# A change to a kernel

A Trainium2 kernel in raw Bass. Each change is traced through the code before it is run; then its result is given, and at the end why.

## The inputs

From the reference program:

~~~python
D_MODEL = 1024
BATCH = 1
SEQ = 512
DEPTH = 1
CHUNK = 64
Q_BLOCK = 128
EPS = 1e-6
D_MIX = D_MODEL
M_HEADS = 4
M_WIDTH = D_MIX // 2
M_HEAD_DIM = M_WIDTH // M_HEADS
CONV_WIDTH = 4
A_HEADS = 4
A_WIDTH = D_MIX - M_WIDTH
A_HEAD_DIM = A_WIDTH // A_HEADS
A_QK_DIM = A_HEAD_DIM // 2
IN_SIZES = (2 * M_WIDTH, M_WIDTH, M_WIDTH, M_HEADS, M_HEADS, A_WIDTH, A_WIDTH, A_WIDTH)
IN_COLS = sum(IN_SIZES)
IN_SPLITS = tuple(int(s) for s in np.cumsum(IN_SIZES)[:-1])
N_GROUPS = 4
EXPERTS_PER_GROUP = 8
N_EXPERTS = N_GROUPS * EXPERTS_PER_GROUP
TOP_K = 2
D_EXPERT = D_MODEL // 2
MOE_BLOCK = 256
PLE_DIM = 256
MIX_WIDTH = D_MODEL
POOL_WIDTH = MIX_WIDTH // 2
POOL_WINDOWS = (2, 4, 8, 16)
N_POOL_GROUPS = len(POOL_WINDOWS)
POOL_GROUP = POOL_WIDTH // N_POOL_GROUPS
HEAD_DIM = 64
ATTN_WIDTH = MIX_WIDTH - POOL_WIDTH
N_Q_HEADS = ATTN_WIDTH // HEAD_DIM
N_KV_HEADS = 2
GQA_GROUP = N_Q_HEADS // N_KV_HEADS
KV_WIDTH = N_KV_HEADS * HEAD_DIM
WINDOW = 128
BLOCK = 128
def setup_inputs(seed=0):
    out = dict(first_inputs(seed))
    for name, value in second_inputs(seed + 1).items():
        if name != "x":
            out[name + "_2"] = value
    return out
def setup_inputs(seed=0):
    import zlib
    import numpy as np
    out = dict(_drawn_inputs(seed))
    spreads = {}
    factors = {'norm1_w': 2.843,
     'b_igate': 64.0,
     'conv_b': 4.494,
     'm_norm_w': 3.349,
     'q_norm_w': 5.755,
     'k_norm_w': 4.75,
     'lambda_q1': 5.272,
     'a_norm_w': 3.881,
     'norm2_w': 3.847,
     'b_group': 6.177,
     'b_expert': 4.472,
     'attn_sinks_2': 200.0,
     'ln1_b_2': 2.889,
     'ln2_b_2': 3.154,
     'b_ple_gate_2': 8.0}
    for name, (base, spread) in spreads.items():
        noise = np.random.default_rng([zlib.crc32(name.encode()), seed]).standard_normal(out[name].shape)
        drawn = base * np.exp(spread * noise) if base else spread * noise
        out[name] = __import__('jax').numpy.asarray(drawn.astype(out[name].dtype))
    for name, factor in factors.items():
        out[name] = (out[name] * factor).astype(out[name].dtype)
    return out
~~~

## The kernel

This version passes the check below. Parts that the changes do not touch are left out, as marked.

~~~python
from contextlib import ExitStack
import numpy as np
import concourse.bass as bass
from concourse import mybir
F32 = mybir.dt.float32
BF16 = mybir.dt.bfloat16
F32R = mybir.dt.float32r
I32 = mybir.dt.int32
ALU = mybir.AluOpType
ACT = mybir.ActivationFunctionType
AX = mybir.AxisListType.X
P = 128
T = 512
D = 1024
TT = T // P
DT = D // P
RING = 6
UNIT = 4096
NEG = -1e30
EPS = 1e-6
LN_EPS = 1e-5
HEADS = 4
HD = 128
QK = 64
LAMBDA_INIT = 0.8 - 0.6
NE = 32
NG = 4
EG = NE // NG
FT = 4
BLK = 64
PER_EXPERT_MAX = -(-T // BLK)
BLOCKS_MAX = 2 * T // BLK + NE
BLOCKS_HELD = BLOCKS_MAX + PER_EXPERT_MAX + 2
NO_ROW = 2 * T
W2_HEADS = 8
PAIRS = W2_HEADS // 2
WINDOW = 128
POOL_STEP = 3
FFT = 4 * D // P
POOL_WINDOWS = (2, 4, 8, 16)
ALPHA = 2.0 ** 0.25
# ... lines 42 to 48 stand in the diff
FF_UNITS = [f"{u}{4 * h + n}" for h in range(2) for u in ("up", "down") for n in range(4)]
SPLIT_2 = FF_UNITS + ["gate0", "gate1"]
UNITS_2 = ["q2", "kv2", "pool2", "mix0", "mix1"] + FF_UNITS + ["gate0", "gate1", "ple"]
DMAS_OF = {"q2": 8, "mix0": 3, "mix1": 3}
SECOND = len(UNITS_1) + 3 * NE
RAW_SLOTS = (2, 3, 4)
HI_SLOTS = (0, 1)
X_SLOT = 5
SPLIT_1 = UNITS_1[:7]
ROOTS = ([("n1", t) for t in range(TT)] + [("aq", t) for t in range(TT)]
         + [("ak", t) for t in range(TT)]
         + [(k, t) for k in ("fd", "fm") for t in range(TT)] + [("n2", t) for t in range(TT)]
         + [("l1", t) for t in range(TT)] + [("l2", t) for t in range(TT)])
PARTS = [(0, 0, UNIT // 2), (0, UNIT // 2, 3 * UNIT // 4), (0, 3 * UNIT // 4, UNIT),
         (1, 0, UNIT // 2), (1, UNIT // 2, UNIT), (2, 0, UNIT // 2), (2, UNIT // 2, UNIT)]
ITEMS = [(i, h, kind) for kind in "dm" for i in range(TT) for h in range(HEADS)]
N_D = len(ITEMS) // 2
S_BANKS, AT_BANK, O_BANKS, FILL_BANK = ((2, 3), (4, 5)), 6, (7, 1), 0
FILL_1 = [(u, n) for u in ("av", "mv", "mo") for n in range(TT)]
NORMED = [(u, n) for u in ("aq", "ak") for n in range(TT)]
def build(nc, A, out):
    ctx = ExitStack()
    def sb(name, shape, dt=F32):
        return ctx.enter_context(nc.sbuf_tensor(name, shape, dt))
    def sem(name):
        return ctx.enter_context(nc.semaphore(name))
    with ctx:
        base = -(-nc.sbuf_base // 32) * 32
        ring = sb("ring", [P, RING, UNIT])
        X = sb("X", [P, TT, D])
        HT = sb("HT", [P, DT, T])
        M = sb("M", [P, 17920])
        def as_r(name, a, *shape):
            return nc.alloc_sbuf_tensor_at(name, [P] + list(shape), F32R, offset=base + 4 * a)
        HT_AT = RING * UNIT + TT * D
# ... lines 84 to 90 left out
        headsel = sb("headsel", [HEADS, HEADS, P])
        wrow = sb("wrow", [HEADS, T])
# ... lines 93 to 97 left out
        st = sb("st", [P, 96])
        cols = sb("cols", [P, 2, TT, HEADS])
        rg = sb("rg", [HEADS, 12])
        lamc = sb("lamc", [P, 4])
        wts = sb("wts", [P, 2, TT])
        dest = sb("dest", [P, 2, TT], I32)
        slot_at = sb("slot_at", [P, 2, 2, TT], I32)
        tab = sb("tab", [1, 2, NE + 1], I32)
        idx = sb("idx", [BLK, 2, 1], I32)
        sink = sb("sink", [P, W2_HEADS])
        bn = sb("bn", [P, 2, 6])
        inv16 = sb("inv16", [P, 16])
        def m(a, *shape):
            v = M[:, a:a + int(np.prod(shape))]
            if len(shape) == 2:
                v = v.rearrange("p (a b) -> p a b", a=shape[0])
            if len(shape) == 3:
                v = v.rearrange("p (a b c) -> p a b c", a=shape[0], b=shape[1])
            return v
        MV, MO = m(0, TT, 512), m(2048, TT, 512)
        QA, KA, AV = m(4096, HEADS, T), m(6144, HEADS, T), m(8192, TT, 512)
        MIXA = m(10240, HEADS, T)
        JUNK3 = m(2048, D)
        JUNK2 = m(0, 2, D)
        PROWS = m(12288, P)[0:N_PARAMS]
        EE = m(12288, 2, 512)
        AD, ATD = (m(13312, 512), m(15360, 512)), m(13824, 512)
        DD, AM, ATM = m(14336, 512), (m(14848, 512), m(13824, 512)), m(15360, 512)
        ND, SQD, NM, SQM = m(15872, 512), m(16384, 512), m(16896, 512), m(17408, 512)
        RI, RF, RT, RB, RR, RM, REM = (m(14336 + 512 * k, T)[0:HEADS] for k in range(7))
        GTOK = m(13312, TT, 8)
        LAMIN = m(13376, 4, QK)[0:1]
        LAMP = m(13632, 2 * QK)[0:1]
        IOS, ROWV = m(10112, BLK).bitcast(I32), m(10176, 2 * TT)
        POS1H, BLK1H, BLKV = m(10240, 2 * TT, BLK), m(10752, 2 * TT, BLOCKS_HELD), m(11264, 2 * TT, BLOCKS_HELD)
# ... lines 133 to 139 stand in the diff
        UPPER, ONESB = m(15872, P // 2).bitcast(BF16), m(15936, P // 2).bitcast(BF16)
        LG = m(8704, TT, NG + NE)
        OHG, D4, EXPG = m(8848, TT, NG), m(8864, TT, NG), m(8880, TT, NG)
        E8, C8, H8, OH1, OH2 = (m(8896 + 32 * k, TT, EG) for k in range(5))
        T32, O1, O2 = (m(9056 + 128 * k, TT, NG, EG) for k in range(3))
        OHS = m(9440, TT * NE // 2).bitcast(BF16).rearrange("p (t e) -> p t e", t=TT)
        NB, BEF, ROOM = m(9568, NE), m(9600, NE), m(8896 + 32, NE)
        TH = m(9632, NE * (PER_EXPERT_MAX - 1))
        IOG, IO8 = m(9856, TT * NG), m(9872, TT * EG)
        IOG4, IO88 = m(9856, TT, NG), m(9872, TT, EG)
        RS = m(9904, 8, TT)
        P2, DM = m(9936, TT), m(9940, TT)
        RANK = m(9952, TT + 1, NE)
        XG, GAIN2 = m(0, D)[0:BLK], m(8576, D)
        XTS = as_r("XTS", M_AT + 1536, DT, 2, BLK)
# ... lines 155 to 167 stand in the diff
        SC2 = m(14336, 3, 2 * 2 * P).rearrange("p n (a k) -> p n a k", a=2)
        PT2 = m(15872, 2, 512)
        ATS = [as_r(f"ats{k}", M_AT + 8192 * k, FFT // 2, T) for k in range(2)]
        SQR = m(16384, 2, T)
        split_hi = [ring_r[k] for k in HI_SLOTS]
        HTS = [v[:, :].rearrange("p (k t) -> p k t", k=DT) for v in (ring_r[X_SLOT], HI[0])]
        LNB1, LNG1 = m(0, D), m(16384, D)
        WP2 = m(16896, 4, P)
        LNG2, LNB2, BG = (HT[:, 2 * k:2 * k + 2, :].rearrange("p a b -> p (a b)") for k in range(3))
        PIN = HT[:, 6:8, :].rearrange("p a b -> p (a b)").rearrange("p (t c) -> p t c", t=TT)
        PET = m(16384, 2, T)
        H5S = [as_r(f"h5s{k}", M_AT + a, DT, T) for k, a in enumerate((0, 8192))]
        GT = m(4096, 2, 512)
        OUT2 = m(12288, TT, D)
        ps = ctx.enter_context(nc.psum_tensor("ps", [P, 8, 512], F32))
        h_rows = nc.dram_tensor("h_rows", [T, D], F32, kind="Internal").ap()
        results = nc.dram_tensor("results", [NO_ROW, D], F32, kind="Internal").ap()
        full = [sem(f"bank_full{b}") for b in range(8)]
        empty = [sem(f"bank_empty{b}") for b in range(8)]
        slot_in = [sem(f"slot_in{s}") for s in range(RING)]
        unit_used = sem("unit_used")
        x_in = [sem(f"x_in{t}") for t in range(TT)]
        small_in = sem("small_in")
        wgates_in = sem("wgates_in")
        sink_in = sem("sink_in")
        router_in = sem("router_in")
        gain2_in = sem("gain2_in")
        consts = sem("consts")
        sumsq = sem("sumsq")
        ms_ready = sem("ms_ready")
        root_done = sem("root_done")
        xn_ready = sem("xn_ready")
# ... lines 200 to 218 left out
        oh_ready = sem("oh_ready")
# ... lines 220 to 244 left out
        y_left = sem("y_left")
# ... lines 246 to 248 left out
        consts2 = sem("consts2")
        bias2 = sem("bias2")
# ... lines 251 to 284 left out
        def filled(eng, key):
            eng.wait_ge(full[turn[key][0]], turn[key][1] + 1)
            return ps[:, turn[key][0], :]
        def leave(ins, key):
            ins.then_inc(empty[turn[key][0]], 1)
        def left(eng, key):
            eng.wait_ge(empty[turn[key][0]], turn[key][1] + 1)
        place, slot_total = {}, [0] * RING
        for n, u in enumerate(UNITS_1):
# ... lines 294 to 297 left out
        slot_total = [c + 16 * NE // 2 for c in slot_total]
        before_in_slot = {}
        last_in_slot = {}
        for n, u in enumerate(UNITS_2):
# ... lines 302 to 318 left out
        def each_expert(eng, work):
# ... lines 320 to 326 left out
            with eng.Fori(0, NE // 2 - 1) as ii:
                for odd in range(2):
                    one(2 * ii + odd, odd, True)
            one(NE - 2, 0, True)
            one(NE - 1, 1, False)
# ... lines 332 to 344 left out
        def _(pe):
# ... lines 346 to 373 left out
            def project(u, n, key, channel_major, parts=(0, 1), bank=None):
# ... lines 375 to 383 left out
                for i, (wp, xp) in enumerate(((0, 0), (1, 0), (0, 1))):
# ... lines 385 to 396 left out
            for n in range(4):
                project("mq", n, ("mq", n), True)
                if n == 0:
                    left(pe, "gates")
                    for g, bank in ((0, 4), (1, 5)):
                        o = open_turn(pe, ("grow", g), bank)
                        for t in range(TT):
                            ins = pe.transpose(o[0:HEADS, t * P:(t + 1) * P],
                                               GTOK[:, t, g * HEADS:(g + 1) * HEADS], ident[:, :])
# ... lines 406 to 410 left out
            for g, src in ((0, RR), (1, REM)):
                for t in range(TT):
                    ins = pe.transpose(o[:, (g * TT + t) * HEADS:(g * TT + t + 1) * HEADS],
                                       src[:, t * P:(t + 1) * P], ident[0:HEADS, 0:HEADS])
            fill_turn(ins, "gcols")
            def normed_turn(k):
                left(pe, NORMED[k])
                transposes(("T",) + NORMED[k], 6 + k % 2, (ND, NM)[k % 2], HEADS)
            for k, (u, n) in enumerate(NORMED):
# ... lines 420 to 422 left out
            def scores(n):
# ... lines 424 to 436 left out
                else:
# ... lines 438 to 446 left out
                    fill_turn(pe.matmul(o[:, 0:W], QKM[:, h, i * P:W], QKM[:, HEADS + h, 0:W],
                                        start=True, stop=True), ("S", n, 1))
            def out_piece(c, t, k0, k1, bank):
                w = unit(pe, f"out{c}").rearrange("p (k c) -> p k c", k=DT)
                key = ("o", c, t)
                if k0 == 0:
                    if c == 0:
                        left(pe, ("F", t, "d"))
                        left(pe, ("F", t, "m"))
                    open_turn(pe, key, bank)
                for k in range(k0, k1):
                    a = HT[:, k, t * P:(t + 1) * P] if k < HEADS else MIXA[:, k - HEADS, t * P:(t + 1) * P]
# ... lines 459 to 476 left out
            def outputs(n):
# ... lines 478 to 491 left out
                if h == HEADS - 1:
                    fill_turn(ins, ("O", i, kind))
            def final_d(i):
                left(pe, ("O", i, "d"))
                transposes(("F", i, "d"), AT_BANK, ND, HEADS)
            def final_m(i):
                pe.wait_ge(fin_ready, i + 1)
                transposes(("F", i, "m"), AT_BANK, NM, HEADS)
# ... lines 500 to 513 left out
            E = NG + NE
            def turn_h(t):
                for c in range(2):
                    pe.wait_ge(hn_ready, t + 1 + (c if t == TT - 1 else 0))
                    transposes(("h2", t, c), 2 + (2 * t + c) % 4, HN[:, t, c * 512:(c + 1) * 512], 4)
# ... lines 519 to 540 left out
            pe.wait_ge(oh_ready, 1)
            o = open_turn(pe, "rank", 6)
            for t in range(TT + 1):
                for j in range(min(t + 1, TT)):
                    ins = pe.matmul(o[:, t * NE:(t + 1) * NE], UPPER if j == t else ONESB,
                                    OHS[:, j, :], start=(j == 0), stop=(j == min(t, TT - 1)))
            fill_turn(ins, "rank")
            pe.wait_ge(slots_hot, 1)
            o = open_turn(pe, "slots", 7)
            for j in range(2 * TT):
                ins = pe.matmul(o[0:BLK, 0:BLOCKS_HELD], POS1H[:, j, :], BLKV[:, j, :], start=(j == 0), stop=(j == 2 * TT - 1))
            fill_turn(ins, "slots")
            def turn_rows(g):
                until(pe, rows_in, g * 16 + 16)
                for k in range(DT):
                    ins = pe.transpose(ps[:, 6, k * BLK:(k + 1) * BLK], XG[:, k * P:(k + 1) * P], ident[0:BLK, 0:BLK])
                ins.then_inc(xt_full, 1)
            def expert_block(e, g, odd, last, ahead):
# ... lines 559 to 566 left out
                def summed(u):
                    until(pe, gu_out, g * 2 + (u + 1))
                    for f in range(FT):
                        bank = 7 if u == 1 and f >= 2 else 2 + u
                        ins = pe.matmul(ps[:, bank, f * BLK:(f + 1) * BLK], GUS[:, u, f * P:(f + 1) * P],
                                        SUM2[:, 0:BLK], start=True, stop=True)
# ... lines 573 to 583 left out
                until(pe, y_left, g * 2 + 1)
# ... lines 585 to 587 left out
                for pair in range(2):
                    until(pe, hid_hi, g * 2 + (pair + 1))
                    for c in range(2):
                        for f in (2 * pair, 2 * pair + 1):
                            ins = pe.matmul(ps[0:BLK, 4 + c, :], HIDS[:, 0, f, :], w_rest[:, f, c * 512:(c + 1) * 512],
# ... lines 593 to 595 left out
                for c in range(2):
                    for a in range(2):
                        for f in range(FT):
                            ins = pe.matmul(ps[0:BLK, 4 + c, :], HIDS[:, a, f, :], w_top[:, f, c * 512:(c + 1) * 512],
# ... lines 600 to 602 left out
            pe.wait_ge(consts2, N_CONSTS2)
# ... lines 604 to 662 left out
            def outputs2(n):
# ... lines 664 to 667 left out
                if j == 0:
                    open_turn(pe, ("O2", i), 7)
# ... lines 670 to 676 left out
                if j == PAIRS - 1:
                    fill_turn(ins, ("O2", i))
# ... lines 679 to 697 left out
            left(pe, ("O2", 3))
# ... lines 699 to 718 left out
            for j, u in enumerate(FF_UNITS):
# ... lines 720 to 722 left out
                if u[:-1] == "up":
# ... lines 724 to 726 left out
                    for f in range(4):
                        key = ("up", 4 * n + f)
                        o = open_turn(pe, key, f)
                        for i, (a, b) in enumerate(((0, 0), (1, 0), (0, 1))):
# ... lines 731 to 748 left out
                def products(t, c):
                    for i, (a, b) in enumerate(((0, 0), (1, 0), (0, 1))):
# ... lines 751 to 770 left out
            wl = unit(pe, "ple")[:, 0:2 * D].rearrange("p (k c) -> p k c", k=2)
            for c in range(2):
# ... lines 773 to 776 left out
                for t in range(TT):
# ... lines 778 to 783 left out
                    for i, (a, b) in enumerate(((0, 0), (0, 1), (1, 0))):
# ... lines 785 to 798 left out
        def _(sp):
            W1, W2, RT_ = A["w_in"][0], A["w_in_2"][0], None
            cols_of = {"mq": C_MQ, "mk": C_MK, "mo": C_MO, "aq": C_AQ, "ak": C_AK, "av": C_AV, "mv": C_MV}
            def load(u):
# ... lines 803 to 813 left out
                elif u == "q2":
                    for h in range(W2_HEADS):
# ... lines 816 to 833 left out
                elif u == "ple":
                    put(dst[:, 0:2 * D].rearrange("p (k c) -> p k c", k=2),
# ... lines 836 to 857 left out
            for k, nm in enumerate(("lambda_q1", "lambda_k1", "lambda_q2", "lambda_k2")):
# ... lines 859 to 861 left out
            sp.dma_start(sink[:, :], A["attn_sinks_2"].to_broadcast([P, W2_HEADS])).then_inc(sink_in, 16)
            for n, u in enumerate(UNITS_1):
# ... lines 864 to 876 left out
            with sp.Fori(1, NE // 2) as ii:
                for odd in range(2):
                    for k, (s, dst, src) in enumerate(load_expert(2 * ii + odd, odd)):
                        freed(2 * ii + (odd - 2), k)
                        sp.dma_start(dst, src).then_inc(slot_in[s], 16)
            for n, u in enumerate(UNITS_2):
                if n < RING:
                    if n == 3:
                        sp.wait_ge(yg_in[TT - 1], 32)
                    freed(NE - 2 + n // 3, n % 3)
# ... lines 887 to 898 left out
        def _(pool):
# ... lines 900 to 902 left out
                made[0] += 1
                if wait:
                    pool.wait_ge(consts, made[0])
            def select(t, pattern, base, mult, op, fill, wait=False):
                const(pool.affine_select(out=t, in_=t, pattern=pattern, base=base, channel_multiplier=mult,
                                         compare_op=op, fill=fill), wait)
            const(pool.memset(ident[:, :], 0.0))
            const(pool.memset(identb[:, :], 0.0))
            const(pool.memset(maskc[:, :], 0.0))
            const(pool.memset(headsel[:, :, :], 0.0))
            const(pool.memset(maskk[:, :], 0.0))
            const(pool.memset(ones[:, :], 1.0))
            const(pool.memset(half[:, :], -0.5))
            const(pool.memset(idx[:, 1, :], NO_ROW))
            const(pool.memset(tab[:, 0, 0:1], 0))
            const(pool.iota(inv16[:, :], [[1, 16]], base=1, channel_multiplier=0,
                            allow_small_or_imprecise_dtypes=True), True)
            select(ident[:, :], [[-1, P]], 0, 1, ALU.not_equal, 1.0)
            select(identb[:, :], [[-1, P]], 0, 1, ALU.not_equal, 1.0)
            select(maskc[:, :], [[-1, P]], 0, 1, ALU.is_ge, NEG)
            select(headsel[:, :, :], [[-1, HEADS], [0, P]], 0, 1, ALU.not_equal, 1.0)
            const(pool.memset(maskk[0:QK, QK:P], NEG))
            assert made[0] == N_CONSTS
            def roots(names, width):
                for nm in names:
                    r = root(*nm)
                    pool.wait_ge(ms_ready, r + 1)
                    pool.tensor_tensor(rsv[:, r, 0:width], msv[:, r, 0:width], half[:, 0:width],
                                       ALU.pow).then_inc(root_done, 1)
            roots([("n1", t) for t in range(TT)], 1)
            roots([(u, t) for u in ("aq", "ak") for t in range(TT)], 8)
            roots([("fd", t) for t in range(TT)], HEADS)
# ... lines 935 to 941 stand in the diff
            pool.iota(TH, [[0, NE], [BLK, PER_EXPERT_MAX - 1]], base=BLK, channel_multiplier=0,
                      allow_small_or_imprecise_dtypes=True).then_inc(consts2, 1)
            pool.iota(IOS, [[1, BLK]], base=0, channel_multiplier=0).then_inc(consts2, 1)
            pool.iota(ROWV, [[P, 2 * TT]], base=-NO_ROW, channel_multiplier=1,
                      allow_small_or_imprecise_dtypes=True).then_inc(consts2, 1)
# ... lines 947 to 972 stand in the diff
                pool.tensor_copy(idx[:, k, :], ids[:, bass.ds(g, 1), k]).then_inc(idx_kept[k], 1)
            def gather_rows():
                pool.indirect_dma_start(
                    out=XG, out_offset=None, in_=h_rows,
                    in_offset=bass.IndirectOffsetOnAxis(idx[:, 0, 0:1], 0),
                    bounds_check=T - 1, oob_is_err=False).then_inc(rows_in, 16)
            def scatter_results():
                pool.indirect_dma_start(
                    out=results, out_offset=bass.IndirectOffsetOnAxis(idx[:, 1, 0:1], 0),
                    in_=YB.rearrange("p c n -> p (c n)"), in_offset=None,
                    bounds_check=NO_ROW - 1, oob_is_err=False).then_inc(y_out, 16)
            def move_rows(e, g, odd, last, ahead):
                until(pool, y_left, g * 2 + 1)
                scatter_results()
                until(pool, xt_full, g + 2)
                pick(0, g + 2)
                until(pool, idx_kept[0], g + 3)
                gather_rows()
                until(pool, y_out, g * 16 + 16)
                pick(1, g)
                until(pool, idx_kept[1], g + 1)
            pool.wait_ge(idx_kept[0], 1)
            gather_rows()
            pool.memset(ASKED, 0.0).then_inc(rows_asked, 1)
            pool.wait_ge(ids_ready, 1)
            pool.wait_ge(xt_full, 1)
            pick(0, 1)
            pool.wait_ge(idx_kept[0], 2)
            gather_rows()
            each_expert(pool, move_rows)
            blocks = pool.value_load(tab[0:1, 0, NE:NE + 1], min_val=0, max_val=BLOCKS_MAX)
            until(pool, y_left, blocks * 2 + 1)
            scatter_results()
            done = [0]
            def step(ins, wait=True):
                ins.then_inc(pool_step, 1)
                done[0] += 1
                if wait:
                    pool.wait_ge(pool_step, done[0])
            for g, w in enumerate(POOL_WINDOWS):
# ... lines 1013 to 1024 left out
            roots([("l1", t) for t in range(TT)] + [("l2", t) for t in range(TT)], 1)
        @block.scalar
        def _(act):
# ... lines 1028 to 1088 left out
            def normed_out(k):
                u, n = NORMED[k]
                key = ("T", u, n)
                q = filled(act, key).rearrange("p (h t) -> p h t", h=HEADS)
# ... lines 1093 to 1129 left out
            def final_out(i, kind):
                dst, gain = (MIXA, R_AN) if kind == "d" else (HT, R_MN)
                key = ("F", i, kind)
                q = filled(act, key).rearrange("p (h t) -> p h t", h=HEADS)
                leave(act.activation(dst[:, 0:HEADS, i * P:(i + 1) * P], q, ACT.Copy, scale=prm[:, gain:gain + 1]), key)
# ... lines 1135 to 1138 left out
            for n in range(len(ITEMS) + 2):
                if n == N_D:
                    for t in range(TT):
                        act.dma_start(HN[:, t, :], xt[:, t, :]).then_inc(x_in[t], 16)
# ... lines 1143 to 1163 left out
                if n == N_D + 4:
                    act.dma_start(GAIN2, A["norm2_w"].to_broadcast([P, D])).then_inc(gain2_in, 16)
                    small(WR[:, :, 0:NG], A["w_group"][0].rearrange("(p k) c -> p k c", p=P), router_in)
                    small(WR[:, :, NG:NG + NE], A["w_expert"][0].rearrange("(p k) c -> p k c", p=P), router_in)
                    small(BR[:, 0:NG], A["b_group"].to_broadcast([P, NG]), router_in)
                    small(BR[:, NG:NG + NE], A["b_expert"].to_broadcast([P, NE]), router_in)
                if n == len(ITEMS):
                    for t in range(2):
# ... lines 1172 to 1174 left out
                        act.activation(X[:, t, :], HN[:, t, :], ACT.Copy).then_inc(x_kept, 1)
# ... lines 1176 to 1179 left out
            def store_rows(u):
                act.wait_ge(hn_ready, u + 1 if u < TT - 1 else TT + 1)
                act.dma_start(h_rows[u * P:(u + 1) * P, :], HN[:, u, :]).then_inc(h_out, 16)
# ... lines 1183 to 1199 left out
            act.activation(EXPG, D4, ACT.Exp).then_inc(r_act, 1)
# ... lines 1201 to 1211 left out
            def block_act(e, g, odd, last, ahead):
# ... lines 1213 to 1221 left out
                act.activation(SG, ps[:, 2, 0:FT * BLK].rearrange("p (f b) -> p f b", f=FT),
# ... lines 1223 to 1234 left out
                for c in range(2):
                    act.wait_ge(y_full, g * 2 + (c + 1))
                    act.activation(YB[:, c, :], ps[0:BLK, 4 + c, :], ACT.Copy).then_inc(y_left, 1)
# ... lines 1238 to 1251 left out
            blocks = act.value_load(tab[0:1, 0, NE:NE + 1], min_val=0, max_val=BLOCKS_MAX)
# ... lines 1253 to 1270 left out
            for n in range(19):
# ... lines 1272 to 1284 left out
                if n >= 6 and (n - 6) % 4 == 0:
                    i = (n - 6) // 4
                    leave(act.activation(MIX2[:, 4:8, i * P:(i + 1) * P],
                                         filled(act, ("O2", i)).rearrange("p (j q) -> p j q", j=PAIRS), ACT.Copy), ("O2", i))
            act.dma_start(LNB1, A["ln1_b_2"].to_broadcast([P, D])).then_inc(ln_in, 16)
            for g in range(4):
                leave(act.activation(MIX2[:, g, :], filled(act, ("pw", g)), ACT.Copy, scale=prm[:, R_PS + g:R_PS + g + 1]), ("pw", g))
            act.dma_start(LNG1, A["ln1_g_2"].to_broadcast([P, D])).then_inc(ln_in, 16)
# ... lines 1293 to 1299 left out
            for j, u in enumerate(FF_UNITS):
# ... lines 1301 to 1308 left out
                if u == "up7":
                    for dst, nm in ((LNG2, "ln2_g_2"), (LNB2, "ln2_b_2"), (BG, "b_ple_gate_2")):
                        act.dma_start(dst, A[nm].to_broadcast([P, D])).then_inc(late_in, 16)
# ... lines 1312 to 1328 left out
        def _(vec):
            steps = [0]
            def step(ins):
                ins.then_inc(dve_step, 1)
                steps[0] += 1
                vec.wait_ge(dve_step, steps[0])
# ... lines 1335 to 1341 left out
            def ms1(t):
                vec.wait_ge(sumsq, t + 1)
                mean_square(t, st[:, t:t + 1], D)
# ... lines 1345 to 1353 left out
            def gained(key, t, c, first):
                w = prm[:, first + 4 * c:first + 4 * c + 4].unsqueeze(2).to_broadcast([P, 4, P])
# ... lines 1356 to 1400 left out
            leave(vec.tensor_scalar(RI, filled(vec, ("grow", 0))[0:HEADS], rg[:, 0:1], None, ALU.add), ("grow", 0))
            leave(vec.tensor_scalar(RF, filled(vec, ("grow", 1))[0:HEADS], rg[:, 1:2], None, ALU.add), ("grow", 1))
# ... lines 1403 to 1407 left out
            for j in range(TT):
                s = slice(j * P, (j + 1) * P)
                step(vec.tensor_tensor_scan(RB[:, s], ones[0:HEADS, :], RF[:, s], 0.0, ALU.mult, ALU.add))
# ... lines 1411 to 1413 left out
            for i in range(TT):
                s = slice(i * P, (i + 1) * P)
                if i:
                    e = rg[:, 7 + i:8 + i]
                    step(vec.tensor_reduce(rg[:, 4:5], wrow[:, (i - 1) * P:i * P], AX, ALU.max))
# ... lines 1419 to 1434 left out
            leave(vec.tensor_copy(cols[:, :, :, :].rearrange("p a t h -> p (a t h)"), filled(vec, "gcols")[:, 0:2 * TT * HEADS]), "gcols")
            for k, nm in enumerate(NORMED):
                vec.wait_ge(sumsq, TT + k + 1)
                p = filled(vec, nm).rearrange("p (g d) -> p g d", g=8)
                step(vec.tensor_reduce(st[:, 8:16], SQS[k % 2].rearrange("p (g d) -> p g d", g=8), AX, ALU.add))
# ... lines 1440 to 1442 left out
                r = rooted(root(*nm)).unsqueeze(2).to_broadcast([P, 8, QK])
# ... lines 1444 to 1449 left out
            def maximum(n):
# ... lines 1451 to 1454 left out
                step(vec.tensor_reduce(st[:, b:b + 2], ps[:, b0:b0 + 2, 0:W], AX, ALU.max))
# ... lines 1456 to 1487 left out
            def heads_of(v):
                return v.rearrange("p (h d) -> p h d", h=HEADS)
            def mean_final(i, kind):
                vec.wait_ge(fin_d_sq if kind == "d" else fin_m_sq, i + 1)
                step(vec.tensor_reduce(st[:, 84:88], heads_of(SQD if kind == "d" else SQM), AX, ALU.add))
                mean_square(root("f" + kind, i), st[:, 84:88], HD, HEADS)
            def final_root(i, kind):
                return rooted(root("f" + kind, i))[:, 0:HEADS].unsqueeze(2).to_broadcast([P, HEADS, HD])
            def final_d(i):
                if i:
                    filled(vec, ("F", i - 1, "d"))
                leave(vec.tensor_tensor(heads_of(ND), heads_of(filled(vec, ("O", i, "d"))), final_root(i, "d"), ALU.mult),
                      ("O", i, "d"))
            def gated_m(i):
# ... lines 1502 to 1506 left out
                r = st[:, 76:80].unsqueeze(2).to_broadcast([P, HEADS, HD])
                p = filled(vec, ("O", i, "m"))
                if i:
                    filled(vec, ("F", i - 1, "m"))
# ... lines 1511 to 1516 left out
            def residual(c, t):
                vec.wait_ge(x_in[t], 32)
                s = slice(c * 512, (c + 1) * 512)
                dst = HN if t < 2 else X
                leave(vec.tensor_tensor(dst[:, t, s], HN[:, t, s], filled(vec, ("o", c, t)), ALU.add), ("o", c, t))
            def ms2(t):
                vec.wait_ge(sumsq, TT + 8 + t + 1)
                mean_square(root("n2", t), st[:, 4 + t:5 + t], D)
            def normed_rows(t):
                vec.scalar_tensor_tensor(out=HN[:, t, :].rearrange("r (k p) -> r k p", k=DT),
                                         in0=X[:, t, :].rearrange("r (p k) -> r k p", k=DT),
                                         scalar=rooted(root("n2", t))[:, 0:1],
                                         in1=GAIN2.rearrange("r (p k) -> r k p", k=DT),
                                         op0=ALU.mult, op1=ALU.mult).then_inc(hn_ready, 1)
            last = root("n2", TT - 1)
            def weighted_half(c):
                left(vec, ("o", c, TT - 1))
                s = slice(c * 512, (c + 1) * 512)
                vec.tensor_tensor(G3.rearrange("r (k p) -> r k p", k=DT)[:, :, c * QK:(c + 1) * QK],
# ... lines 1536 to 1578 left out
            turned_rows(0)
            turned_rows(1)
            ms2(2)
            normed_rows(2)
            residual(0, TT - 1)
            weighted_half(0)
            vec.wait_ge(sumsq, TT + 8 + TT)
            step(vec.tensor_scalar(st[:, 83:84], st[:, 7:8], 1.0 / D, EPS, ALU.mult, ALU.add))
            turned_rows(2)
            residual(1, TT - 1)
            weighted_half(1)
            vec.wait_ge(sumsq, TT + 8 + TT + 1)
            vec.scalar_tensor_tensor(out=msv[:, last, 0:1], in0=st[:, 82:83], scalar=1.0 / D, in1=st[:, 83:84],
                                     op0=ALU.mult, op1=ALU.add).then_inc(ms_ready, 1)
            vec.wait_ge(weighted, 2)
            for c in range(2):
                vec.tensor_scalar(HN[:, TT - 1, c * 512:(c + 1) * 512], G3[:, c * 512:(c + 1) * 512],
                                  rooted(last)[:, 0:1], None, ALU.mult).then_inc(hn_ready, 1)
            leave(vec.tensor_copy(HT[:, 0:4, (TT - 1) * P:T],
                                  filled(vec, ("h2", TT - 1, 0)).rearrange("p (k t) -> p k t", k=4)), ("h2", TT - 1, 0))
            def over(v, *shape):
                return v.to_broadcast([P] + list(shape))
            E = NG + NE
            vec.wait_ge(router_in, 64)
            leave(vec.tensor_tensor(LG, filled(vec, "route")[:, 0:TT * E].rearrange("p (t e) -> p t e", t=TT),
                                    over(BR.unsqueeze(1), TT, E), ALU.add), "route")
            left(vec, "route")
            vec.wait_ge(consts2, 8)
            step(vec.tensor_reduce(RS[:, 0, :], LG[:, :, 0:NG], AX, ALU.max))
            vec.tensor_tensor(D4, LG[:, :, 0:NG], over(RS[:, 0, :].unsqueeze(2), TT, NG), ALU.subtract).then_inc(r_dve, 1)
            def first_of(dst, hit, iota, n):
                step(vec.scalar_tensor_tensor(out=C8[:, :, 0:n], in0=hit, scalar=-100.0, in1=iota, op0=ALU.mult, op1=ALU.add))
# ... lines 1611 to 1618 stand in the diff
            for k, oh in enumerate((OH1, OH2)):
                step(vec.tensor_reduce(RS[:, 2 + k, :], E8, AX, ALU.max))
                step(vec.tensor_tensor(H8, E8, over(RS[:, 2 + k, :].unsqueeze(2), TT, EG), ALU.is_equal))
# ... lines 1622 to 1646 stand in the diff
            step(vec.tensor_tensor(POS1H, over(pos, 2 * TT, BLK), over(IOS.unsqueeze(1), 2 * TT, BLK), ALU.is_equal))
            step(vec.tensor_tensor(BLK1H, over(blk, 2 * TT, BLOCKS_HELD),
                                   over(IOS[:, 0:BLOCKS_HELD].unsqueeze(1), 2 * TT, BLOCKS_HELD), ALU.is_equal))
            vec.tensor_tensor(BLKV, BLK1H, over(ROWV.unsqueeze(2), 2 * TT, BLOCKS_HELD), ALU.mult).then_inc(slots_hot, 1)
            step(vec.tensor_copy(tab[:, 1, 0:NE], NB[0:1]))
            vec.tensor_scalar(tab[:, 0, 1:NE + 1], BEF[0:1], 1.0 / BLK, None, ALU.mult).then_inc(tab_ready, 1)
            vec.wait_ge(r_act, 2)
            step(vec.tensor_reduce(RS[:, 4, :], EXPG, AX, ALU.add))
            step(vec.scalar_tensor_tensor(out=RS[:, 5, :], in0=P2, scalar=1.0, in1=RS[:, 4, :], op0=ALU.add, op1=ALU.mult))
            step(vec.reciprocal(wts[:, 0, :], RS[:, 5, :]))
            vec.tensor_tensor(wts[:, 1, :], wts[:, 0, :], P2, ALU.mult).then_inc(wts_ready, 1)
            leave(vec.tensor_scalar(ROWF, filled(vec, "slots")[0:BLK, 0:BLOCKS_HELD], float(NO_ROW), None, ALU.add), "slots")
            left(vec, "slots")
            step(vec.tensor_scalar(HALF2, ROWF, float(T), -float(T), ALU.is_ge, ALU.mult))
            vec.tensor_tensor(idx[:, 0, :], ROWF[:, 0:1], HALF2[:, 0:1], ALU.add).then_inc(idx_kept[0], 1)
            step(vec.tensor_copy(ids[:, :, 1], ROWF))
            vec.tensor_tensor(ids[:, :, 0], ROWF, HALF2, ALU.add).then_inc(ids_ready, 1)
            def weights_lo(e, part, odd):
                u, a, b = PARTS[part]
                s, c = expert_slots(odd)[u], slice(a, b)
                vec.wait_ge(w_hi, e * 7 + (part + 1))
                vec.tensor_tensor(ring_r[s][:, c], ring[:, s, c], HI[u][:, c].bitcast(F32),
                                  ALU.subtract).then_inc(w_lo, 1)
            def rows_lo(g):
                vec.wait_ge(xt_hi, g + 1)
                vec.tensor_tensor(XTS[:, :, 1, :], ps[:, 6, :].rearrange("p (k b) -> p k b", k=DT),
                                  XTS[:, :, 0, :].bitcast(F32), ALU.subtract).then_inc(xt_lo, 1)
            def block_vec(e, g, odd, last, ahead):
                if ahead:
                    weights_lo(e + 1, 0, 1 - odd)
                vec.wait_ge(sg_ready, g + 1)
                for pair in range(2):
                    vec.wait_ge(sum_full, g * 3 + (pair + 2))
                    f = slice(2 * pair, 2 * pair + 2)
                    vec.tensor_tensor(HIDG[:, f, :], SG[:, f, :],
                                      ps[:, (3, 7)[pair], 0:FT * BLK].rearrange("p (f b) -> p f b", f=FT)[:, f, :],
                                      ALU.mult).then_inc(hid_gated, 1)
                vec.wait_ge(hid_hi, g * 2 + 2)
                vec.tensor_tensor(HIDS[:, 1, :, :], HIDG, HIDS[:, 0, :, :].bitcast(F32), ALU.subtract).then_inc(hid_ready, 1)
                rows_lo(g + 1)
                if ahead:
                    for part in range(1, 7):
                        weights_lo(e + 1, part, 1 - odd)
            vec.wait_ge(rows_asked, 1)
            for part in range(3):
                weights_lo(0, part, 0)
            rows_lo(0)
            for part in range(3, 7):
                weights_lo(0, part, 0)
            each_expert(vec, block_vec)
            vec.wait_ge(wts_ready, 1)
            for t in range(TT):
                vec.wait_ge(yg_in[t], 32)
                step(vec.scalar_tensor_tensor(out=X[:, t, :], in0=YG[:, 0, t, :], scalar=wts[:, 0, t:t + 1], in1=X[:, t, :],
                                              op0=ALU.mult, op1=ALU.add))
                vec.scalar_tensor_tensor(out=X[:, t, :], in0=YG[:, 1, t, :], scalar=wts[:, 1, t:t + 1], in1=X[:, t, :],
                                         op0=ALU.mult, op1=ALU.add).then_inc(x3_ready, 1)
            for t in range(TT):
# ... lines 1705 to 1714 stand in the diff
                if n >= 3:
                    filled(vec, ("PT", n - 3))
                for a in range(2):
                    leave(vec.scalar_tensor_tensor(out=SC2[:, n % 3, a, lo:], in0=filled(vec, ("S2", n, a))[:, lo:2 * P],
                                                   scalar=QK ** -0.5, in1=BM[:, j + PAIRS * a, lo:], op0=ALU.mult, op1=ALU.add),
                          ("S2", n, a))
                left(vec, ("S2", n, 0))
                left(vec, ("S2", n, 1))
                snk = sink[:, j:j + PAIRS + 1:PAIRS]
                step(vec.tensor_reduce(st[:, b:b + 2], SC2[:, n % 3, :, lo:], AX, ALU.max))
                step(vec.tensor_tensor(st[:, b:b + 2], st[:, b:b + 2], snk, ALU.max))
                step(vec.tensor_scalar(st[:, b + 2:b + 4], st[:, b:b + 2], -1.0, None, ALU.mult))
                vec.tensor_tensor(st[:, b + 6:b + 8], snk, st[:, b:b + 2], ALU.subtract).then_inc(nmax2, 1)
            def probabilities(n):
                lo, b = (P if n < PAIRS else 0), 32 + 8 * (n % 3)
                vec.wait_ge(exp2, 3 * n + 3)
                step(vec.tensor_tensor(st[:, b + 4:b + 6], st[:, b + 4:b + 6], st[:, b + 6:b + 8], ALU.add))
                step(vec.reciprocal(st[:, b + 4:b + 6], st[:, b + 4:b + 6]))
                for a in range(2):
                    vec.tensor_scalar(SC2[:, n % 3, a, lo:], SC2[:, n % 3, a, lo:], st[:, b + 4 + a:b + 5 + a], None,
                                      ALU.mult).then_inc(pr2_ready, 1)
            for n in range(17):
                if n < 16:
                    biased(n)
                if n:
                    probabilities(n - 1)
            def residual(c, t, key, scale=ALPHA):
                s = slice(c * 512, (c + 1) * 512)
                leave(vec.scalar_tensor_tensor(out=X[:, t, s], in0=X[:, t, s], scalar=scale, in1=filled(vec, key),
                                               op0=ALU.mult, op1=ALU.add), key)
            def ln_stats(name, t, key):
                b = 48 + 2 * t
# ... lines 1747 to 1777 left out
            for j, u in enumerate(FF_UNITS):
# ... lines 1779 to 1824 left out
_OUT = (1, T, D)
# ... lines 1826 to 1838 left out
~~~

## The check

Each version is built for the chip and then run in the instruction-level simulator with its race detector on. The run must end, and the outputs must be finite and agree with the reference within bounds. A version can fail by a data race, a semaphore race, a deadlock, NaN or inf, wrong values, a read of memory that it has not written, or a refusal by the build. The simulator fills memory that was never written with NaN and refuses most reads of bytes that still belong to an earlier tile. The race detector takes semaphore waits and drains, with what follows from them, as order. Queue order serves between TensorE's matmuls and transposes, except in the row-tile case below; on another engine it does not order a compute instruction's write after an earlier compute instruction's read, whatever the distance. It also counts as data races, when nothing orders them, two engines on one PSUM bank and 32-partition quadrant, reads included; two matmuls from different row tiles of one tiling mode into one bank and quadrant; and two Pool instructions in which different Q7 cores both read or both write the same 16 partitions, the cores being counted from each operand's start partition. A wait on an engine's compute instruction covers its earlier compute instructions. Most reads of SBUF or PSUM bytes last written under another tensor's name are refused, padding included.

## Change 1, to the kernel above

~~~diff
--- before.py
+++ after.py
@@ -42,7 +42,7 @@
 C_MQ, C_MK, C_MV, C_MO, C_GATES, C_AQ, C_AK, C_AV = 0, 512, 1024, 1536, 2048, 2056, 2568, 3080
 R_N1, R_N2, R_CB, R_CW, R_MN, R_AN, R_PS, R_QN, R_KN = 0, 8, 16, 24, 56, 57, 58, 62, 63
 N_PARAMS = 64
-N_CONSTS2 = 17
+N_CONSTS2 = 16
 N_SMALL = 17
 N_CONSTS = 15
 UNITS_1 = ["mq", "mk", "aq", "ak", "av", "mv", "mo", "out0", "out1"]
@@ -133,7 +133,7 @@
         ASKED = m(15488, 1)[0:1]
         ROWF, HALF2 = m(15360, BLOCKS_HELD)[0:BLK], m(15424, BLOCKS_HELD)[0:BLK]
         QKM = X[:, :, :].rearrange("p t d -> p (t d)").rearrange("p (c t) -> p c t", c=8)
-        HN, G3 = m(4096, TT, D), m(13312, D)
+        HN, G3 = m(4096, TT, D), m(0, D)
         WR = m(8192, DT, NG + NE)
         BR = m(8480, NG + NE)
         SQS = (SQD, SQM)
@@ -155,13 +155,14 @@
         YB = m(2560, 2, 512)[0:BLK]
         SG, HIDG = m(3584, FT, BLK), m(3840, FT, BLK)
         ids = m(15232, 2 * BLOCKS_HELD)[0:BLK].bitcast(I32).rearrange("p (n o) -> p n o", o=2)
-        SUM2 = m(14592, 2 * BLK)
+        SUM2 = m(12800, 2 * BLK)
         HIDS = as_r("HIDS", M_AT + 14720, 2, FT, BLK)
         GUS = m(15872, 2, 512)
         HI = [as_r(f"hi{u}", a, UNIT) for u, a in enumerate((HT_AT, M_AT + UNIT, M_AT + 2 * UNIT))]
         YG = m(4096, 2, TT, D)
         BM = m(12288, W2_HEADS, 2 * P)
-        DISTI, BANDM = m(14336, 2 * P), m(17408, 2 * P)
+        DISTI, BANDM = BM[:, 0, :], BM[:, 1, :]
+        BIAS0 = m(17408, 2 * P)
         Q2, K2, V2, U2, DP = m(0, PAIRS, T), m(2048, T), m(2560, TT, P), m(3072, 4, T), m(5120, 4, T)
         MIX2 = m(7168, DT, T)
         PW = m(11264, 2, T)
@@ -935,7 +936,7 @@
             filled(pool, ("F", TT - 1, "d"))
             pool.memset(UPPER, 1.0).then_inc(consts2, 1)
             pool.memset(ONESB, 1.0).then_inc(consts2, 1)
-            pool.iota(IOG, [[0, TT], [1, NG]], base=0, channel_multiplier=0,
+            pool.iota(IOG, [[0, TT], [-1, NG]], base=NG, channel_multiplier=0,
                       allow_small_or_imprecise_dtypes=True).then_inc(consts2, 1)
             pool.iota(IO8, [[0, TT], [1, EG]], base=0, channel_multiplier=0,
                       allow_small_or_imprecise_dtypes=True).then_inc(consts2, 1)
@@ -947,26 +948,24 @@
             pool.wait_ge(consts2, 7)
             pool.affine_select(out=UPPER, in_=UPPER, pattern=[[1, P]], base=0, channel_multiplier=-1,
                                compare_op=ALU.is_gt, fill=0.0).then_inc(consts2, 1)
-            roots([("fm", t) for t in range(TT)], HEADS)
-            roots([("n2", t) for t in range(TT)], 1)
-            filled(pool, ("F", TT - 1, "m"))
-            pool.memset(XG, 0.0).then_inc(consts2, 1)
-            pool.memset(YB, 0.0).then_inc(y_left, 1)
             pool.iota(DISTI, [[-1, 2 * P]], base=P, channel_multiplier=1,
                       allow_small_or_imprecise_dtypes=True).then_inc(consts2, 1)
             pool.memset(SUM2, 0.0).then_inc(consts2, 1)
+            pool.memset(BANDM, 0.0).then_inc(consts2, 1)
             pool.wait_ge(consts2, 11)
             for k in range(-1, 2):
                 pool.affine_select(out=SUM2, in_=SUM2, pattern=[[-1, 2 * BLK]], base=k * BLK, channel_multiplier=1,
                                    compare_op=ALU.not_equal, fill=1.0).then_inc(consts2, 1)
                 pool.wait_ge(consts2, 13 + k)
-            pool.memset(BANDM, 0.0).then_inc(consts2, 1)
-            pool.wait_ge(consts2, 15)
             pool.affine_select(out=BANDM, in_=BANDM, pattern=[[-1, 2 * P]], base=P, channel_multiplier=1,
                                compare_op=ALU.is_ge, fill=NEG).then_inc(consts2, 1)
-            pool.wait_ge(consts2, 16)
+            pool.wait_ge(consts2, 15)
             pool.affine_select(out=BANDM, in_=BANDM, pattern=[[1, 2 * P]], base=-1, channel_multiplier=-1,
                                compare_op=ALU.is_ge, fill=NEG).then_inc(consts2, 1)
+            roots([("fm", t) for t in range(TT)], HEADS)
+            roots([("n2", t) for t in range(TT)], 1)
+            filled(pool, ("F", TT - 1, "m"))
+            pool.memset(ASKED, 0.0).then_inc(y_left, 1)
             pool.wait_ge(h_out, 16 * TT)
             pool.wait_ge(tab_ready, 1)
             def pick(k, g):
@@ -1611,8 +1610,9 @@
                 step(vec.tensor_reduce(RS[:, 1, :], C8[:, :, 0:n], AX, ALU.min))
                 step(vec.tensor_tensor(dst, C8[:, :, 0:n], over(RS[:, 1, :].unsqueeze(2), TT, n), ALU.is_equal))
             vec.wait_ge(r_dve, 1)
-            step(vec.tensor_scalar(H8[:, :, 0:NG], D4, 0.0, None, ALU.is_equal))
-            first_of(OHG, H8[:, :, 0:NG], IOG4, NG)
+            step(vec.scalar_tensor_tensor(out=C8[:, :, 0:NG], in0=D4, scalar=0.0, in1=IOG4, op0=ALU.is_equal, op1=ALU.mult))
+            step(vec.tensor_reduce(RS[:, 1, :], C8[:, :, 0:NG], AX, ALU.max))
+            step(vec.tensor_tensor(OHG, C8[:, :, 0:NG], over(RS[:, 1, :].unsqueeze(2), TT, NG), ALU.is_equal))
             le = LG[:, :, NG:E].rearrange("p t (g j) -> p t g j", g=NG)
             step(vec.tensor_tensor(T32, le, over(OHG.unsqueeze(3), TT, NG, EG), ALU.mult))
             step(vec.tensor_reduce(E8, T32.rearrange("p t g j -> p t j g"), AX, ALU.add))
@@ -1622,25 +1622,25 @@
                 first_of(oh, H8, IO88, EG)
                 if k == 0:
                     step(vec.scalar_tensor_tensor(out=E8, in0=oh, scalar=NEG, in1=E8, op0=ALU.mult, op1=ALU.add))
+            step(vec.tensor_tensor(H8, OH1, OH2, ALU.add))
+            vec.tensor_tensor(OHS.rearrange("p t (g j) -> p t g j", g=NG), over(OHG.unsqueeze(3), TT, NG, EG),
+                              over(H8.unsqueeze(2), TT, NG, EG), ALU.mult).then_inc(oh_ready, 1)
             for o, oh in ((O1, OH1), (O2, OH2)):
                 step(vec.tensor_tensor(o, over(OHG.unsqueeze(3), TT, NG, EG), over(oh.unsqueeze(2), TT, NG, EG), ALU.mult))
-            O1F, O2F = (o.rearrange("p t g j -> p t (g j)") for o in (O1, O2))
-            vec.tensor_tensor(OHS, O1F, O2F, ALU.add).then_inc(oh_ready, 1)
             vec.tensor_tensor(DM, RS[:, 3, :], RS[:, 2, :], ALU.subtract).then_inc(r_dve, 1)
-            leave(vec.tensor_copy(RANK, filled(vec, "rank")[:, 0:(TT + 1) * NE].rearrange("p (t e) -> p t e", e=NE)), "rank")
-            left(vec, "rank")
+            rank = filled(vec, "rank")[:, 0:(TT + 1) * NE].rearrange("p (t e) -> p t e", e=NE)
             th = TH.rearrange("p (e q) -> p e q", e=NE)
             q7 = PER_EXPERT_MAX - 1
-            step(vec.tensor_tensor(th, over(RANK[:, TT, :].unsqueeze(2), NE, q7), th, ALU.is_gt))
+            step(vec.tensor_tensor(th, over(rank[:, TT, :].unsqueeze(2), NE, q7), th, ALU.is_gt))
             step(vec.tensor_reduce(NB, th, AX, ALU.add))
             step(vec.tensor_scalar(ROOM, NB, 1.0, float(BLK), ALU.add, ALU.mult))
             step(vec.tensor_tensor_scan(BEF, ones[:, 0:NE], ROOM, 0.0, ALU.mult, ALU.add))
             step(vec.tensor_tensor(ROOM, BEF, ROOM, ALU.subtract))
-            step(vec.tensor_tensor(RANK[:, 0:TT, :], RANK[:, 0:TT, :], over(ROOM.unsqueeze(1), TT, NE), ALU.add))
+            leave(vec.tensor_tensor(RANK[:, 0:TT, :], rank[:, 0:TT, :], over(ROOM.unsqueeze(1), TT, NE), ALU.add), "rank")
+            left(vec, "rank")
             both = m(9056 + 128, 2, TT, NE)
             step(vec.tensor_tensor(both, both, over(RANK[:, 0:TT, :].unsqueeze(1), 2, TT, NE), ALU.mult))
-            step(vec.tensor_reduce(RS[:, 6:8, :], both, AX, ALU.add))
-            step(vec.tensor_copy(dest[:, :, :], RS[:, 6:8, :]))
+            step(vec.tensor_reduce(dest[:, :, :], both, AX, ALU.add))
             step(vec.tensor_scalar(slot_at[:, 0, :, :], dest[:, :, :], BLK - 1, None, ALU.bitwise_and))
             step(vec.tensor_scalar(slot_at[:, 1, :, :], dest[:, :, :], BLK.bit_length() - 1, None, ALU.logical_shift_right))
             pos, blk = (slot_at[:, a, :, :].rearrange("p k t -> p (k t)").unsqueeze(2) for a in range(2))
@@ -1705,10 +1705,13 @@
                 leave(vec.tensor_copy(HT[:, 4:8, t * P:(t + 1) * P],
                                       filled(vec, ("x3", t, 1)).rearrange("p (k t) -> p k t", k=4)), ("x3", t, 1))
             vec.wait_ge(sink_in, 16)
-            for h in range(W2_HEADS):
-                vec.scalar_tensor_tensor(out=BM[:, h, :], in0=DISTI, scalar=-(2.0 ** -(h + 1)), in1=BANDM,
+            for n, h in enumerate((*range(2, W2_HEADS), 0, 1)):
+                if h == 1:
+                    vec.wait_ge(bias2, n)
+                vec.scalar_tensor_tensor(out=BM[:, h, :] if h else BIAS0, in0=DISTI, scalar=-(2.0 ** -(h + 1)), in1=BANDM,
                                          op0=ALU.mult, op1=ALU.add).then_inc(bias2, 1)
             vec.wait_ge(bias2, W2_HEADS)
+            step(vec.tensor_copy(BM[:, 0, :], BIAS0))
             def biased(n):
                 i, j = divmod(n, PAIRS)
                 lo, b = (P if i == 0 else 0), 32 + 8 * (n % 3)
~~~

### Trace

1. Hunks in order.
 - `N_CONSTS2` goes 17→16.
 - `G3` moves from m(13312) to m(0,D).
 - `SUM2` moves to 12800..12928. `DISTI`/`BANDM` become BM heads 0 and 1 (12288..12544, 12544..12800). `BIAS0` is 17408..17664.
 - `IOG` counts down from NG.
 - On Pool, the DISTI/SUM2/BANDM work moves ahead of the "fm"/"n2" roots. The XG and YB memsets go, and an `ASKED` memset carries the `y_left` increment.
 - On Vector, the group one-hot is rewritten and OHS is built from OHG and H8.
 - The rank counts are read straight from PSUM bank 6, and `dest` is written by a reduce.
 - The bias loop is reordered, with head 0 staged in BIAS0.

2. Does the consts2 count agree with its waits?
 - Seven producers, UPPER to ROWV, give 7; the UPPER select gives 8; DISTI 9, SUM2 10, BANDM 11. `pool.wait_ge(consts2, 11)` covers both memsets.
 - The selects give 12, 13, 14, and `13 + k` for k=-1,0,1 waits for 12, 13, 14.
 - The first BANDM select gives 15, waited; the second gives 16 = N_CONSTS2.
 - Vector's `consts2, 8` still covers IOG, IO8, TH, IOS, ROWV and UPPER. All increments come from one engine in one order.

3. Can moving this block ahead of `roots([("fm", ...)])` deadlock?
 - The added waits are on Pool's own increments. The outside wait `filled(pool, ("F", TT - 1, "d"))` already stood before the fm roots. No new cross-engine edge appears.

4. Who owns 12288..12928 when Pool now writes there, before F(3,"m")?
 - PROWS and `EE = m(12288, 2, 512)` lie there. EE stands beside AD/ATD, the "d" buffers; the "m" buffers DD, AM and ATM are 13824..15872.
 - The Pool block begins after F(3,"d"), a PE transpose later than every "d" product and so than the reads that fed them.
 - The lines that use EE are left out; an "m" use of it is not shown.
 - MIXA ends at 12288 and HI[2] spans 8192..12288, so neither touches the region. XTS, YB, SG, HIDG, HIDS (14720..15232), ids and GUS miss it too.

5. Is SUM2 safe until the experts end?
 - BM head 2 is 12800..13056 and covers SUM2. Vector writes it after all `("x3", t, 1)` turns, which PE fills after its last expert matmuls. PE takes SUM2 itself behind `pe.wait_ge(consts2, N_CONSTS2)`.

6. Bias loop, order h = 2,3,4,5,6,7,0,1.
 - n=0..5 write heads 2..7; n=6 writes BIAS0 for head 0; n=7 is h=1.
 - Before h=1 the code waits for bias2 ≥ 7, so every other reader of BANDM is finished. Head 1 then writes exactly over its own in1, element for element, with DISTI still intact in BM[:,0].
 - After bias2 ≥ 8 the copy from BIAS0 overwrites DISTI, and `step` waits for it. `biased(0)` then reads finished heads.
 - DISTI and BANDM reach Vector through PE's wait on all 16 and PE's later increments. BIAS0 misses PT2 (ending 16896) and WP2 (ending 17408).

7. XG loses its zeroing. What do rows skipped by the gather hold?
 - idx for an empty slot is NO_ROW - T = 512, above `bounds_check=T - 1`, so that row keeps its bytes.
 - XG is m(0, D)[0:64], and G3 is now the same bytes on all 128 partitions under the same tensor, M. `weighted_half` fills columns c*64..c*64+64 of each of eight 128-column groups. Two halves cover all 1024 columns, with finite values.
 - Empty rows therefore carry finite junk. Their results have index NO_ROW and are dropped by `bounds_check=NO_ROW - 1`. Matmuls mix no token rows, and the SUM2 pattern adds only rows a block apart.

8. Does the gather overwrite G3 too early?
 - G3's last reads carry hn_ready increments 4 and 5. `store_rows(3)` waits for hn_ready TT+1, its DMA feeds h_out, and Pool waits `h_out, 16 * TT` before gathering. Ordered.

9. Does G3 collide with earlier users of m(0, 1024)?
 - MV lies there. The first G3 write follows `left(vec, ("o", 0, TT - 1))`, a PE turn after all the O matmuls.
 - JUNK2 = m(0, 2, D) also overlaps. The squares for rows 0 to 2 are finished by `ms2(2)`, which waits for sumsq TT+8+3 before `weighted_half(0)`.
 - Where ScalarE throws the squares of row 3 is in left-out lines. Columns 0..1023 would race with G3; JUNK2's second row or JUNK3 would not. This is the main unseen point.

10. YB loses its memset.
 - The first scatter waits for y_left ≥ 1 and reads m(2560, ...)[0:64]. Those bytes carry finite values under M, and idx[:,1,:] is NO_ROW, so no row is stored.
 - Row-norm work on ScalarE precedes h_out through sumsq and hn_ready, and Pool has waited for that.
 - y_left still starts with one Pool increment, then rises two per block, so `g * 2 + 1` keeps its meaning.
 - ASKED (15488) is inside ATM; `filled(pool, ("F", TT - 1, "m"))` puts its memset after PE's reads. The second ASKED memset uses the same Pool core and the same bytes.

11. Group one-hot.
 - IOG holds 4,3,2,1 per token. `(D4 == 0) * IOG4` leaves a positive distinct value at each maximum and 0 elsewhere, so the max picks the first maximum and equality marks exactly one. This matches first_of on ties. Each step is waited.

12. OHS.
 - H8 = OH1 + OH2 is stepped, then OHG times H8 gives the same 0/1 values as O1 + O2. The broadcast shapes are those already used for T32 and O1.
 - ROOM at 8928 aliases C8, not H8 (8960), and no later write reaches H8 while OHS reads it.

13. Rank straight from PSUM.
 - Each instruction has one PSUM input, as the Trainium skill's PSUM page requires of VectorE.
 - `rank[:, TT, :]` is consumed by a stepped compare; the final add does `leave`, and `left` waits for it. Bank 6 is next written by `turn_rows`, after rows_in, which follows this chain.
 - RANK[:, TT, :] now stays unwritten, but only `0:TT` is read.

14. `step(vec.tensor_reduce(dest[:, :, :], both, AX, ALU.add))` writes int32 directly.
 - Each sum has one nonzero term, an integer of at most a few thousand. The Trainium skill's VectorE page says arithmetic is fp32 inside and exact below 2^24, so the value matches the former copy.
 - The page on scalar operands and state refuses int32 for accumulator reads; this reduce is a plain output, not an accumulator read. int32 is four bytes wide. Whether the builder objects to an add reduction into int32 is not printed, and the Trainium skill does not say.
 - RS rows 6 and 7 have no other printed reader.

15. Weighing.
 - No printed line shows a fault. Possible ones are a refusal of the int32 reduce, met first at the build, and a race between G3 and the left-out square output of row 3.
 - The riskiest new access is G3 at m(0, D) doubling as XG's initial contents. `pool.wait_ge(h_out, 16 * TT)` and the two complete halves of G3 close its printed side. The forecast is a pass.

Verdict before the run: it passes the check (chance of passing: 70 in 100).

### Result

The version was refused by the build.

~~~text
ValueError: Not accumulating in float32! This might be a precision bug. Fix or silence `with nc.allow_low_precision(reason=...):`
  line 1839, in kernel: build(nc, args, out)
  line 1327, in build: @block.vector
  line 1643, in _: step(vec.tensor_reduce(dest[:, :, :], both, AX, ALU.add))
~~~

## Trying a fix

Steps 14 and 15 left open a refusal of the int32 reduce. Line 1643 meets it: `tensor_reduce` with `ALU.add` into `dest`, declared `I32`, raises "Not accumulating in float32!". The repair must sum in float32 and convert afterwards; restoring `RS[:, 6:8, :]` and `tensor_copy` does both.

~~~diff
--- before.py
+++ after.py
@@ -1641,5 +1641,6 @@
             both = m(9056 + 128, 2, TT, NE)
             step(vec.tensor_tensor(both, both, over(RANK[:, 0:TT, :].unsqueeze(1), 2, TT, NE), ALU.mult))
-            step(vec.tensor_reduce(dest[:, :, :], both, AX, ALU.add))
+            step(vec.tensor_reduce(RS[:, 6:8, :], both, AX, ALU.add))
+            step(vec.tensor_copy(dest[:, :, :], RS[:, 6:8, :]))
             step(vec.tensor_scalar(slot_at[:, 0, :, :], dest[:, :, :], BLK - 1, None, ALU.bitwise_and))
             step(vec.tensor_scalar(slot_at[:, 1, :, :], dest[:, :, :], BLK.bit_length() - 1, None, ALU.logical_shift_right))
~~~

The reduce now accumulates into a float32 view, and the stepped copy converts the finished integers before `slot_at` reads them. `RS[:, 6:8, :]` is free there, and the extra `step` keeps its own count. The build stopped early, so races of the moved `G3`, or an unseen use of `EE` beside the moved constants, may still show. The printed orders favour a pass. Chance of passing: 77 in 100.

The patched version failed with a data race.

~~~text
RaceCondition: Single-core race (core 0)
WRITE(M) without proper synchronization with prior op WRITE(M) which is Pool instruction #61, but this WRITE is only synchronized with Pool instructions through #60.
Prior Instruction I-5593 :  PL Memset wait:S[bank_full6]>=45 out=[dt.float32@M_set+15488:[[17920, 1], [1, 1]]] mode=Const constant=0  update:S[y_left]++1
Current Instruction I-5600 :  PL Memset out=[dt.float32@M_set+15488:[[17920, 1], [1, 1]]] mode=Const constant=0  update:S[rows_asked]++1
~~~

### A second try, on top of the first

The first fault is gone: the version builds and runs, and a race that the refusal hid now shows. Pool instruction #61, I-5593, is the `ASKED` memset that the change added with `y_left`. I-5600 is the older memset of the same word, 15488, with `rows_asked`. The waits between them cover Pool only through #60: `h_out`, `tab_ready` and `idx_kept[0]` follow other work and none needs `y_left`. Step 10 took one core and equal bytes as enough, but the detector wants a wait. The second memset must wait for the first, so `pool.wait_ge(y_left, 1)` goes before it. ScalarE's later increments follow down products that PE starts only after `y_left` reaches 1, so they come after the increment counted. No other printed pair of rewritten Pool constants lacks its wait.

~~~diff
--- before.py
+++ after.py
@@ -993,4 +993,5 @@
             pool.wait_ge(idx_kept[0], 1)
             gather_rows()
+            pool.wait_ge(y_left, 1)
             pool.memset(ASKED, 0.0).then_inc(rows_asked, 1)
             pool.wait_ge(ids_ready, 1)
~~~

The wait names exactly the increment of the prior memset, which precedes it in Pool's own stream, so it orders the two writes and cannot deadlock. No count changes. The run had already passed the `G3` writes and the router chain in the stream. What remains unproved is the expert phase with `XG` and `YB` no longer zeroed, and the bias loop; their printed waits hold, so a pass is likely. Chance of passing: 84 in 100.

The patched version passed the check.

The last run confirms both mends together: the sum in F32 with a separate conversion, and the wait on `y_left`. The wait adds real order between the two `ASKED` memsets, so the patch cures the fault for the check. It gives up the fused write into `dest`. A word of its own for the first memset would be another place to mend. The first try's "must" was too strong: the message also offers `nc.allow_low_precision` around the reduce, which was not tried. The second try's order for ScalarE's increments also rests on the `y_full` increments on PE, which are in left-out lines. The patched version was not run on a chip.

## Why change 1 failed

The rule that decides the build is the message's own: an add reduction must accumulate in float32 unless `nc.allow_low_precision` silences the refusal, and the builder judges the output's dtype. Before change 1 the sum went into `RS[:, 6:8, :]`, a view of `M` with the default dtype F32, and `tensor_copy` alone met the integer tile.

The sums themselves were not shown to be in danger. Each has at most one nonzero term, an integer position below 58 × 64 = 3712, and the VectorE page of the Trainium skill gives FP32 compute, exact below 2^24. The message says only "might be a precision bug".

The second rule is the race detector's. Two Pool writes to one element need a wait that covers the first or an explicit drain between them, even on one core and with equal values; the earlier place in Pool's stream did not serve. Before the change `ASKED` had one memset, and the first `y_left` increment rode on `pool.memset(YB, 0.0)`, which touches other bytes. That both writes store 0.0 means that no wrong value was shown.

On a chip. The build refuses this version, so no program exists and nothing reaches a chip.

The trace in hindsight. Step 14 reached the right line and left it open. Its argument from value exactness could not settle the question, since the builder checks the dtype, and its remark about accumulator reads concerned another instruction.

The printed code offered the contrast. The other printed add reductions, such as those into `E8`, `NB`, `RS[:, 4, :]` and `st[:, 84:88]`, all write F32 tiles.

Step 10 saw both `ASKED` memsets and stopped at "the same Pool core and the same bytes". Equal bytes are what makes the pair conflict. The check's text takes waits and drains as order and grants queue order to TensorE alone, so the question to ask was which wait covered the first memset.

Step 15 was wrong to say that no printed line shows a fault, and its forecast of a pass was wrong: it gave 70 with a question open at the build. The count of 16 on `consts2`, the wait for 7 before h=1 and the start value of `y_left` hold, and the patched version passed with all three unchanged.

To carry over. When a change fuses an add `tensor_reduce` with the copy that converts its result, check the reduction's output dtype: without `nc.allow_low_precision` this builder refuses an int32 output here, even where every sum is exact. When a memset is added only to carry an increment, give it bytes that nothing else writes, or a wait before the next write.
